# A change to a kernel

A Trainium2 kernel in raw Bass. Each change is traced through the code before it is run; then its result is given, and at the end why.

## The inputs

From the reference program:

~~~python
D_MODEL = 1024
BATCH = 1
SEQ = 1024
DEPTH = 2
DEC_BATCH = 8
DEC_SEQ = 4
PAST_LEN = 2048
PAGE_SIZE = 128
N_EVEN = (DEPTH + 1) // 2
N_ODD = DEPTH // 2
W_CONV = D_MODEL // 2
CONV_WIDTH = 31
N_HEADS = 8
HEAD_DIM = 64
KV_HEADS = 2
GROUP = N_HEADS // KV_HEADS
W_ATTN = N_HEADS * HEAD_DIM
KV_W = 2 * KV_HEADS * HEAD_DIM
CMP_STRIDE = 16
CMP_BLOCK = 2 * CMP_STRIDE
SEL_BLOCK = 64
N_SEL = 16
WINDOW = 512
Q_BLOCK = 128
W_POOL = D_MODEL
POOL_WINDOWS = (2, 4, 8, 16)
N_POOL_GROUPS = 4
POOL_GROUP_W = W_POOL // N_POOL_GROUPS
POOL_MAX = 16
LN_EPS = 1e-5
NEG_INF = -1e30
SEL_FORCE = 1e9
DEEPNORM_ALPHA = (2 * DEPTH) ** 0.25
DEEPNORM_BETA = (8 * DEPTH) ** -0.25
EVEN_SPLITS = (W_CONV, W_CONV, W_CONV, W_ATTN, KV_W, KV_W, KV_W, 3 * N_HEADS, W_ATTN)
E_IN = 3 * W_CONV + 2 * W_ATTN + 3 * KV_W + 3 * N_HEADS
kernel_name = 'hybrid_conv_nsa_pool_decoder_step'
~~~

The reference program's inputs, by name, type and shape:

~~~text
x_prompt: float32 [1, 1024, 1024]
x_sample: float32 [8, 4, 1024]
cache_kv_cmp: float32 [1, 160, 128, 2, 2, 64]
cache_kv_sel: float32 [1, 160, 128, 2, 2, 64]
state_win_kv: float32 [1, 8, 512, 2, 2, 64]
state_conv: float32 [1, 8, 30, 512]
state_pool: float32 [1, 8, 15, 1024]
page_table: int32 [8, 16]
w_in_even: float32 [1, 1024, 3352]
w_cmp: float32 [1, 32, 2, 2, 64]
conv_w: float32 [1, 31, 512]
conv_b: float32 [1, 512]
conv_ln_g: float32 [1, 512]
conv_ln_b: float32 [1, 512]
w_out_even: float32 [1, 1024, 1024]
w_in_odd: float32 [1, 1024, 2048]
w_pool_grp: float32 [1, 4, 256, 256]
pool_scale: float32 [1, 1024]
w_out_odd: float32 [1, 1024, 1024]
ln_g: float32 [2, 1024]
ln_b: float32 [2, 1024]
~~~

## The kernel

This version passes the check below. Parts that the changes do not touch are left out, as marked.

~~~python
from contextlib import ExitStack
import numpy as np
import concourse.bass as bass
from concourse import mybir
F32 = mybir.dt.float32
F32R = mybir.dt.float32r
BF16 = mybir.dt.bfloat16
I32 = mybir.dt.int32
ALU = mybir.AluOpType
ACT = mybir.ActivationFunctionType
AX = mybir.AxisListType.X
P = 128
D = 1024
SEQ = 1024
DB, DS = 8, 4
NSAMP = DB * DS
T = SEQ + NSAMP
CH = T // 3
KT = D // P
NTT = SEQ // P + 1
WC = 512
CW = 31
HD = 64
GROUP = 4
PAST, PAGE = 2048, 128
NPG = PAST // PAGE
CSTR = 16
NCP = SEQ // CSTR - 1
NCS = (PAST + DS) // CSTR - 1
# ... lines 30 to 33 left out
WIN = 512
# ... lines 35 to 43 left out
VW = PMAX - 1 + SEQ
VS = PMAX - 1 + DS
# ... lines 46 to 48 left out
PAIRS = (0, 5, 5, 5, 5, 3, 3, 3, 3)
# ... lines 50 to 58 left out
def program(nc, x_prompt, x_sample, cache_kv_cmp, cache_kv_sel, state_win_kv, state_conv, state_pool, page_table,
# ... lines 60 to 63 left out
    with ctx:
# ... lines 65 to 67 left out
        def at(name, shape, dt, off):
            return nc.alloc_sbuf_tensor_at(name, shape, dt, offset=base + off)
# ... lines 70 to 74 left out
        PS = ctx.enter_context(nc.psum_tensor("PS", [P, 8, 512], F32))
# ... lines 76 to 83 left out
        Y = at("Y", [P, 4, T], F32, 147936)
# ... lines 85 to 99 left out
        def const(name, shape, dt=F32):
# ... lines 101 to 104 left out
        ident = const("ident", [P, P])
# ... lines 106 to 108 left out
        ULAST_AT = cur[0]
# ... lines 110 to 118 left out
        VC = at("VC", [64, P], F32, ULAST_AT)
# ... lines 120 to 153 left out
        TM = at("TM", [P, NTT, 768], F32, 164832)
# ... lines 155 to 232 left out
        s_rowt, s_rowc, s_rowst, s_winst, s_tap0 = sems("s_rowt", "s_rowc", "s_rowst", "s_winst", "s_tap0")
# ... lines 234 to 426 left out
        def dve_program(v):
# ... lines 428 to 514 left out
            TAPS = [(pair, t, i) for pair in range(2) for t in range(1, CW) for i in (2 * pair, 2 * pair + 1)]
            done = [0]
            def taps(n):
                for c in range(done[0], min(done[0] + n, len(TAPS))):
                    pair, t, i = TAPS[c]
# ... lines 520 to 550 left out
            for c in range(3):
                v.wait_ge(s_mean, c + 1)
                cols = slice(c * CH, c * CH + CH)
# ... lines 554 to 556 left out
            for c in range(3):
                cols = slice(c * CH, c * CH + CH)
# ... lines 559 to 566 left out
        def pe_program(pe):
# ... lines 568 to 607 left out
            def first(c, kks):
# ... lines 609 to 653 left out
            def one(m, between=()):
                pe.wait_ge(s_wl, m + 1)
                pe.wait_ge(s_ev, m + 1)
                pairs = PAIRS[m] if m < len(PAIRS) else 0
# ... lines 658 to 720 left out
            for n in range(5):
# ... lines 722 to 725 left out
                else:
                    if n == 3:
                        pe.wait_ge(s_stdc, 2)
                    for t in range(2):
                        for a in range(2):
                            ins = pe.transpose(PS[:, 3 + n, (2 * t + a) * P:(2 * t + a) * P + P], KV[:, 3 + 2 * a, tok(2 * n + t)],
                                               ident[:, :])
                ins.then_inc(s_tmt, 1)
            pe_late(pe)
        (s_sc, s_nm, s_exp, s_rc, s_scl, s_tpt, s_pted, s_ptea, s_pv, s_om, s_oh, s_ol) = sems(
# ... lines 736 to 743 stand in the diff
        CMPB, SELBR, WINB = 0, 1, 2
        UNITS = [(qt, gp, br) for qt in (3, 2, 1, 0, 4, 5, 6, 7) for gp in range(2) for br in (SELBR, WINB, CMPB)]
        NP = 2 * len(UNITS)
        NO = 2 * (SEQ // P)
        QBD = at("QBD", [P, DB, 32], F32, 122496)
# ... lines 749 to 753 left out
        WM4 = SE[:, 15:19]
        EMX, ENM, EDN, ERC = (SE[:, 27 + 4 * i:31 + 4 * i] for i in range(4))
# ... lines 756 to 774 stand in the diff
                return PTS[:, n:n + k, :] if n < 8 else TM[:, n - 8:n - 8 + k, 256:384]
            return PTW[:, n - 16:n - 16 + k, :] if n < 18 else TM[:, 8, P * (n - 18):P * (n - 18 + k)].rearrange("p (j r) -> p j r", j=k)
        def window(b):
            return TM[:, 4 * (b % 2):4 * (b % 2) + 4, 0:256]
        (s_qbd, s_gr, s_wc0, s_wc1, s_cnm, s_cex, s_pcn, s_rank, s_snm, s_eex, s_ern, s_esc, s_pvb,
         s_xf, s_xe) = sems(
            "s_qbd", "s_gr", "s_wc0", "s_wc1", "s_cnm", "s_cex", "s_pcn", "s_rank", "s_snm", "s_eex",
            "s_ern", "s_esc", "s_pvb", "s_xf", "s_xe")
        s_wc = [s_wc0, s_wc1]
        s_ring = sems("s_ring0", "s_ring1")
        (s_pvq,) = sems("s_pvq")
        def key_tiles(u):
            qt, _, br = UNITS[u]
            return {SELBR: list(range(qt + 1)), WINB: list(range(max(0, qt - 4), qt + 1)), CMPB: [0]}[br]
        def nkeys(u):
            return NCP if UNITS[u][2] == CMPB else P * len(key_tiles(u))
# ... lines 791 to 797 stand in the diff
            if br == CMPB:
                return mask_cmp[:, 56 - 8 * qt:56 - 8 * qt + NCP]
            if br == WINB and qt >= 4:
                return MASKW[:, :]
            return MASKC[:, SEQ - n:SEQ]
        NB = 4
        row_bank, row_waits, holder, nxt = [], [], {}, 0
        for j in range(2 * NP):
            n = banks_each(j // 4)
            nxt = (nxt + n - 1) // n * n % NB
            row_waits.append(max(holder.get(nxt + i, -1) for i in range(n)))
            row_bank.append(nxt)
            for i in range(n):
# ... lines 811 to 942 stand in the diff
                return s_cex, 2
            return s_xe, filled[x] - (filled[x] > filled[("csc",)])
        def scores_of(p, h):
            u, b0 = p // 2, row_bank[2 * p + h]
# ... lines 947 to 954 stand in the diff
            return slice(64 * pair, 64 * pair + 64)
# ... lines 956 to 974 stand in the diff
                    pe.wait_ge(*emptied(BANK7[filled[x] - 2]))
            def sample(x):
                if x[0] == "csc":
# ... lines 978 to 982 left out
                    ins.then_inc(s_xf, 1)
                elif x[0] == "gs":
# ... lines 985 to 989 left out
                    ins.then_inc(s_xf, 1)
                elif x[0] == "pct":
                    bank7_free(x)
                    pe.wait_ge(s_pcn, 4)
                    for a in range(2):
# ... lines 995 to 1015 stand in the diff
                    for n, keys in enumerate((KV[:, 2, SEQ:T], KV[:, 4, SEQ:T])):
                        for b in range(4 * x[1], 4 * x[1] + 4):
                            ins = pe.matmul(PS[rows_of(b), 7, n * NSAMP:n * NSAMP + NSAMP], QBD[:, b, :], keys, start=True, stop=True)
# ... lines 1019 to 1038 stand in the diff
                        for i in range(2):
                            pe.wait_ge(s_wc[i], 16 * (3 * a + 3))
                    four = range(4 * a, 4 * a + 4)
# ... lines 1042 to 1064 left out
                    ins.then_inc(s_pvb if part == PV_PARTS - 1 else s_pvq, 1)
                elif x[0] == "ot":
                    bank7_free(x)
                    pe.transpose(PS[:, 7, 0:P], OS[:, x[1], :], ident[:, :]).then_inc(s_xf, 1)
            pe.wait_ge(s_ev, 2 + NM + 1)
            values_from = next(p for p in range(NP) if max(row_bank[2 * p:2 * p + 2]) + banks_each(p // 2) > 3)
            for ev in order["PE"]:
                if ev == ("S", values_from):
                    values_copied(pe)
                if ev[0] == "S":
                    p = ev[1]
                    u = p // 2
                    qt, gp, br = UNITS[u]
                    g = 2 * gp + p % 2
                    k0, nk = P * key_tiles(u)[0], nkeys(u)
                    for b in range(0, nk, 512):
                        w = min(512, nk - b)
# ... lines 1082 to 1127 stand in the diff
                    act.wait_ge(s_cnm, 1)
                    for a in range(2):
                        act.activation(PC[:, a, 0:NCS], PS[:, 7, a * P:a * P + NCS], ACT.Exp, bias=ENM[:, a:a + 1], scale=SCALE,
                                       accum_out=EDN[:, a:a + 1]).then_inc(s_cex, 1)
                elif x[0] == "sexp":
                    _, a, k = x
                    act.wait_ge(s_snm, a + 1)
# ... lines 1135 to 1161 stand in the diff
                    act_out_weights(act, 0, (ev[1],))
                else:
                    sample(ev)
        def dve_attention(v, link):
            def recip(p):
                c = stat(p, 0)
                d = DEN[:, c:c + 2]
                v.wait_ge(s_exp, 2 * p + 2)
# ... lines 1170 to 1172 left out
            def lowest(out, in0, mask, acc):
                return v.tensor_tensor_reduce(out=out, in0=in0, in1=mask, scale=-SCALE, scalar=1e27, op0=ALU.add, op1=ALU.min,
                                              accum_out=acc)
            def sample(x):
                if x[0] == "cmax":
                    v.wait_ge(s_xf, filled[("csc",)])
# ... lines 1179 to 1199 left out
                elif x[0] == "rank":
                    _, a, n = x
# ... lines 1202 to 1228 left out
                elif x[0] == "take":
# ... lines 1230 to 1236 left out
                    if x[0] == "sc":
                        i = x[2]
                        lowest(SS[:, i * 512:i * 512 + 512].rearrange("p (j n) -> p j n", j=4),
                               PS[:, 7, :].rearrange("p (j n) -> p j n", j=4),
                               M128[:, a, :].unsqueeze(1).to_broadcast([P, 4, P]), LOW[:, i:i + 1]).then_inc(s_xe, 1)
                    elif x[0] == "scw":
# ... lines 1243 to 1245 left out
                        lowest(SW[r, 0:WIN], PS[r, 7, :], MASKC[r, 0:WIN], LOW[r, 5:6]).then_inc(s_xe, 1)
                    elif x[0] == "new":
                        lowest(SS[:, PAST:], PS[:, 7, 0:NSAMP], NEWM[:, a, :], LOW[:, 4:5])
                        lowest(SW[:, WIN:], PS[:, 7, NSAMP:2 * NSAMP], NEWM[:, a, :], LOW[:, 6:7]).then_inc(s_xe, 1)
                    else:
                        for h in range(2):
                            hb = HD * h
                            o = BG[hb:hb + HD, :, SEQ + 16 * a:SEQ + 16 * a + 16].rearrange("p g (b t) -> p b g t", t=DS)
                            src = PS[hb:hb + HD, 7, 0:P].rearrange("p (b h g t) -> p b h g t", b=4, h=2, g=GROUP)[:, :, h]
                            ins = v.tensor_tensor(o, src, o, ALU.mult)
                        ins.then_inc(s_xe, 1)
            v.wait_ge(s_masks, 1)
# ... lines 1258 to 1273 stand in the diff
                    i = ev[1]
                    v.wait_ge(s_ah, i + 1)
                    v.tensor_tensor(XL[:, i, :], Y[:, i, :], XHf[:, i, :], ALU.subtract).then_inc(s_al, 1)
                elif ev[0] == "queries":
                    dve_queries(v, link)
                elif ev[0] == "wol":
                    v.wait_ge(s_pvq, PV_PARTS)
# ... lines 1281 to 1285 left out
            v.wait_ge(s_om, NO)
# ... lines 1287 to 1308 left out
        def pool_attention(po, link):
            def gather(a, q):
# ... lines 1311 to 1316 left out
            for ev in order["POOL"]:
                if ev[0] == "C":
# ... lines 1319 to 1321 left out
                    qt, gp, br = UNITS[u]
                    po.wait_ge(s_rc, p + 1)
                    for h in range(2):
                        c = (GROUP * h + 2 * gp + p % 2) * 3 + br
                        x = probs(u, 2 * (p % 2) + h, 0, nkeys(u))
                        po.tensor_scalar(x, x, RCP[:, stat(p, h):stat(p, h) + 1], GTOK[:, qt, c:c + 1], ALU.mult, ALU.mult)\
                            .then_inc(s_scl, 1)
                elif ev[0] == "sscale":
                    _, a, i = ev
                    x = (SS, SW)[i]
                    po.wait_ge(s_ern, a + 1)
                    po.wait_ge(s_scl, 2 * scaled_pairs)
                    po.tensor_scalar(x[:, :], x[:, :], ERC[:, 2 + i:3 + i], GR[:, a, 1 + i:2 + i], ALU.mult, ALU.mult)\
                        .then_inc(s_esc, 1)
                    po.wait_ge(s_esc, 2 * a + i + 1)
                elif ev[0] == "prep":
                    pool_prep(po, link)
                elif ev[0] == "gather":
                    _, a, q = ev
# ... lines 1341 to 1347 stand in the diff
                        po.wait_ge(s_al, 4)
                    gather(a, q % 4)
                elif ev[0] == "cast":
# ... lines 1351 to 1353 left out
                    po.tensor_copy(XH[:, i, :], Y[:, i, :]).then_inc(s_ah, 1)
                elif ev[0] == "wol":
                    po.wait_ge(s_pvq, PV_PARTS)
                    pool_out_weight(po, 0, ev[1])
        def sp_windows(sp, pair):
            for b in (2 * pair, 2 * pair + 1):
# ... lines 1360 to 1366 stand in the diff
                if a == 0:
                    sp.wait_ge(s_pvq, 4)
                    sp_windows(sp, 2)
        def dve_queries(v, link):
            v.wait_ge(s_tmt, 5)
            link(v.memset(QBD[:, :, :], 0.0))
            for h in range(2):
                hb = HD * h
# ... lines 1375 to 1377 left out
        def dve_prep(v, link):
# ... lines 1379 to 1384 left out
            new = NEWM[:, :, :].rearrange("p a (b t) -> p (a b) t", t=DS)
            link(v.tensor_tensor(new, new, NM4.unsqueeze(1).to_broadcast([P, 2 * DB, DS]), ALU.add))
        (s_prep,) = sems("s_prep")
        def pool_prep(po, link):
# ... lines 1389 to 1391 left out
            new = NEWM[:, :, :].rearrange("p a (b t) -> p a b t", t=DS)
# ... lines 1393 to 1406 left out
        def dve_join(v):
            def low(tt):
# ... lines 1409 to 1423 left out
        R = [at("R0", [P, 3, D], F32, 134144), at("R1", [P, 3, D], F32, 139520)]
# ... lines 1425 to 1443 left out
        def sp_out_loads(sp, layer):
            s = OUT
            def rows():
# ... lines 1447 to 1525 left out
            po.tensor_tensor(WOL[:, kk, :], raw_out(layer, kk), WOH[:, kk, :].bitcast(F32), ALU.subtract).then_inc(OUT["wol"], 1)
# ... lines 1527 to 1568 left out
        def pe_out(pe, layer):
            s = OUT
            def turn(tt):
                n = ntok(TILES[tt])
                wait_out(pe, layer, "aff", tt + 1)
                if tt >= 2:
                    wait_out(pe, layer, "xl", 2 * (tt - 1))
                for hf in range(2):
                    for j in range(4):
                        ins = pe.transpose(PS[:, 4 + 2 * (tt % 2) + hf, j * P:j * P + n],
                                           R[layer][0:n, tt % 3, (4 * hf + j) * P:(4 * hf + j + 1) * P], ident[0:n, 0:n])
                    ins.then_inc(s["xt"], 1)
# ... lines 1581 to 1689 left out
        V = at("V", [P, KT, VW + DB * VS], F32, 67584)
# ... lines 1691 to 1992 left out
def kernel(**inputs):
# ... lines 1994 to 1997 left out
    for name in _INS:
        a = np.ascontiguousarray(inputs[name])
        arrays["in_" + name] = a
        args.append(nc.dram_tensor("in_" + name, a.shape, mybir.dt.from_np(a.dtype), kind="ExternalInput").ap())
    for i, shape in enumerate(_OUTS):
        args.append(nc.dram_tensor(f"out_{i}", shape, F32, kind="ExternalOutput").ap())
# ... lines 2004 to 2006 left out
~~~

## The check

Each version is built for the chip and then run in the instruction-level simulator with its race detector on. The run must end, and the outputs must be finite and agree with the reference within bounds. A version can fail by a data race, a semaphore race, a deadlock, NaN or inf, wrong values, a read of memory that it has not written, or a refusal by the build. The simulator fills memory that was never written with NaN and refuses most reads of bytes that still belong to an earlier tile.

## Change 1, to the kernel above

~~~diff
--- before.py
+++ after.py
@@ -736,8 +736,8 @@
             "s_sc", "s_nm", "s_exp", "s_rc", "s_scl", "s_tpt", "s_pted", "s_ptea", "s_pv", "s_om", "s_oh", "s_ol")
         PRS = at("PRS", [P, GROUP, SEQ], F32, 16896)
         PRW = at("PRW", [P, GROUP, WIN + P], F32, 50688)
-        PRC = at("PRC", [P, GROUP, 64], F32, 60928)
-        PT = [at(f"PT{i}", [P, 512], F32, o) for i, o in enumerate((61952, 64000, 123520))]
+        PRC = [at(f"PRC{x}", [P, 64], F32, o) for x, o in enumerate((67072, 67328, 126112, 126368))]
+        PT = [at("PT0", [P, 2, 512], F32, 60928), at("PT1", [P, 2, 14624], F32, 65024)]
         MASKC = at("MASKC", [P, SEQ], BF16, 202976)
         MASKW = at("MASKW", [P, WIN + P], BF16, 205024)
         NMX, DEN, RCP = (STAT[:, 12 * i:12 * i + 12] for i in range(3))
@@ -756,19 +756,19 @@
         EDN2 = SE[:, 44:45]
         TI = at("TI", [P, 8], I32, 125824)
         NEWM = at("NEWM", [P, 2, NSAMP], F32, 125856)
-        PTN = at("PTN", [NSAMP, 2, P], F32, 66048)
         LOW = at("LOW", [P, 8], F32, 126624)
         GSM = at("GSM", [P, P], F32, 192480)
         LT = at("LT", [P, NFREE, NFREE], F32, 114048)
         RG = at("RG", [P, NFREE, NFREE], F32, 192480)
         RE = at("RE", [P, NFREE, NFREE], F32, 196096)
         RING = at("RING", [P, 2, 4, 1024], F32, 126720)
-        KTS = [at(f"KTS{i}", [P, 512], F32, o) for i, o in enumerate((114048, 116096, 101376, 103424))]
+        KTS = [at(f"KTS{i}", [P, 2, 512], F32, o) for i, o in enumerate((114048, 101376))]
         SS = at("SS", [P, PAST + NSAMP], F32, 192480)
         SW = at("SW", [P, WIN + NSAMP], F32, 200800)
         PTS = at("PTS", [P, 8, P], F32, 159488)
         PTW = at("PTW", [P, 2, P], F32, 163584)
         M128, PC, PTC, OS = (TM[:, 2 * i:2 * i + 2, 512:640] for i in range(4))
+        PTN = TM[0:NSAMP, 8, 256:768].rearrange("p (j r) -> p j r", j=2)[:, :, 0:P]
         M32, CNT, SCR = (TM[:, 2 * i:2 * i + 2, 256:288] for i in range(3))
         def turned(n, k):
             if n < 16:
@@ -791,7 +791,9 @@
         def banks_each(u):
             return -(-nkeys(u) // 512)
         def probs(u, x, k0, n):
-            return {SELBR: PRS, WINB: PRW, CMPB: PRC}[UNITS[u][2]][:, x, k0:k0 + n]
+            if UNITS[u][2] == CMPB:
+                return PRC[x][:, k0:k0 + n]
+            return {SELBR: PRS, WINB: PRW}[UNITS[u][2]][:, x, k0:k0 + n]
         def mask_of(u):
             qt, _, br = UNITS[u]
             n = nkeys(u)
@@ -811,132 +813,186 @@
                 holder[nxt + i] = j
             nxt = (nxt + n) % NB
         TURNS = [(u, i) for u in range(len(UNITS)) for i in range(len(key_tiles(u)))]
-        unit_last_turn = {u: t for t, (u, i) in enumerate(TURNS)}
+        PAIRED = []
+        for q in range(0, len(UNITS), 3):
+            ts = [t for t, (u, i) in enumerate(TURNS) if q <= u < q + 3]
+            PAIRED += [ts[k:k + 2] for k in range(0, len(ts), 2)]
+        last_turn = {TURNS[t][0]: k for k, ts in enumerate(PAIRED) for t in ts}
         PV_PARTS = 6
-        todo = {e: {} for e in ("PE", "DVE", "ACT", "POOL")}
-        def step(engine, kind, what, ns, *after):
-            todo[engine].setdefault(kind, []).append((what, ns, [x for x in after if x]))
+        PE_END, SOON, FREED = 210, 140, 60
+        BY_ROWS, WHOLE, BY_QUARTERS, BY_HALVES = "64 rows", "128 by 128", "32 columns", "64 columns"
+        SWITCH, NEAR = 150, 100
+        SCALE_NS = {63: 430, 128: 446, 256: 670, 384: 712, 512: 945, 640: 874, 768: 978, 896: 1087, 1024: 1194}
+        todo, about = {e: {} for e in ("PE", "DVE", "ACT", "POOL")}, {}
+        def step(engine, kind, what, ns, *after, mode=None):
+            todo[engine].setdefault(kind, []).append(what)
+            about[what] = (engine, kind, ns, [x for x in after if x], mode)
+        def turn(kind, what, blocks, after, copied):
+            step("PE", kind, what, 62 * blocks, *after, mode=BY_ROWS)
+            step("ACT", "P", ("ACT", what), 120 + 60 * blocks, (what, PE_END), *copied)
+            step("DVE", "P", ("DVE", what), 130 + 70 * blocks, (what, PE_END), *copied)
         for p in range(NP):
             u, n = p // 2, nkeys(p // 2)
-            step("PE", "S", ("S", p), 120 + 1.8 * n, *{("E", w // 2, w % 2) for w in row_waits[2 * p:2 * p + 2] if w >= 0})
+            step("PE", "S", ("S", p), max(10 + 1.67 * n, 160), *{(("M", w // 2, w % 2), SOON) for w in row_waits[2 * p:2 * p + 2] if w >= 0},
+                 mode=BY_ROWS)
             for h in range(2):
-                step("DVE", "M", ("M", p, h), 110 + 1.06 * n, ("S", p))
-                step("ACT", "E", ("E", p, h), 250 + 0.84 * n, ("M", p, h), ("T", unit_last_turn[u - 3]) if u >= 3 else None)
-            step("DVE", "R", ("R", p), 170 if UNITS[u][2] != CMPB else 450, ("E", p, 1))
-            step("POOL", "C", ("C", p), 660 + 1.7 * n, ("R", p))
-        for t, (u, i) in enumerate(TURNS):
-            step("PE", "T", ("T", t), 520, ("C", 2 * u), ("C", 2 * u + 1), ("P", t - 2) if t >= 2 else None)
-            step("PE", "V", ("V", t), 550, ("P", t), ("O", u // 3 - 1) if u % 3 == 0 and i == 0 and u else None)
+                step("DVE", "M", ("M", p, h), 120 + 1.05 * n, (("S", p), PE_END), (("T", last_turn[u - 3]), FREED) if u >= 3 else None)
+                step("ACT", "E", ("E", p, h), 280 + 0.84 * n, (("M", p, h), 195))
+            step("DVE", "R", ("R", p), 165 if UNITS[u][2] != CMPB else 460, (("E", p, 1), SOON))
+            step("POOL", "C", ("C", p), 2 * SCALE_NS[n] - 60, (("R", p), 100))
+        for k, ts in enumerate(PAIRED):
+            u = TURNS[ts[-1]][0]
+            turn("T", ("T", k), 4 * len(ts), ((("C", 2 * u), 160), (("C", 2 * u + 1), 160)), ((("V", k - 2), FREED),) if k >= 2 else ())
+            fresh = TURNS[ts[0]][1] == 0 and TURNS[ts[0]][0] % 3 == 0
+            step("PE", "V", ("V", k), 420 * len(ts), (("ACT", ("T", k)), SOON), (("DVE", ("T", k)), SOON),
+                 (("O", u // 3 - 1), SOON) if fresh and k else None, mode=BY_HALVES)
         for n in range(NO):
-            step("DVE", "O", ("O", n), 420, ("V", unit_last_turn[3 * n + 2]))
+            step("DVE", "O", ("O", n), 420, (("V", last_turn[3 * n + 2]), PE_END))
         step("DVE", "Q", ("queries",), 1800)
         for i in range(4):
-            step("POOL", "A", ("cast", i), 1030)
-            step("DVE", "H", ("H", i), 1250, ("cast", i))
-        RANK_LAG = 1000
+            step("POOL", "A", ("cast", i), 1290)
+            step("DVE", "H", ("H", i), 1690, (("cast", i), 100))
         BANK7 = []
         bank7 = [None]
-        def fill(x, ns, *after):
-            step("PE", "X", x, ns, bank7[0], *after)
+        def fill(x, ns, *after, mode=BY_QUARTERS):
+            step("PE", "X", x, ns, bank7[0], *after, mode=mode)
             if x[0] != "pv" or x[2] == PV_PARTS - 1:
                 BANK7.append(x)
         def take(engine, x, ns, *after):
-            step(engine, "X", ("take", x), ns, x, *after)
-            bank7[0] = ("take", x)
-        fill(("csc",), 1200, ("queries",))
-        step("DVE", "X", ("cmax",), 800, ("csc",))
-        step("ACT", "X", ("cexp",), 750, ("cmax",))
-        bank7[0] = ("cexp",)
-        step("DVE", "X", ("cnorm",), 800, ("cexp",))
-        fill(("gs",), 800, ("cnorm",))
-        take("DVE", ("gs",), 1400)
-        fill(("pct",), 400, ("take", ("gs",)))
-        take("ACT", ("pct",), 450)
+            step(engine, "X", ("take", x), ns, (x, PE_END), *after)
+            bank7[0] = (("take", x), SOON)
+        def copied(x):
+            return (("ACT", x), SOON), (("DVE", x), SOON)
+        fill(("csc",), 430, (("queries",), SOON))
+        step("DVE", "X", ("cmax",), 900, (("csc",), PE_END))
+        step("ACT", "X", ("cexp",), 750, (("cmax",), 100))
+        bank7[0] = (("cexp",), SOON)
+        step("DVE", "X", ("cnorm",), 900, (("cexp",), 100))
+        fill(("gs",), 440, (("cnorm",), SOON), mode=WHOLE)
+        take("DVE", ("gs",), 1500)
+        fill(("pct",), 220, (("take", ("gs",)), SOON), mode=WHOLE)
+        take("ACT", ("pct",), 380)
         step("POOL", "X", ("gather", 0, 0), 5000)
         step("POOL", "X", ("prep",), 3300)
-        step("POOL", "X", ("gather", 0, 1), 5000, ("H", 3))
-        step("DVE", "X", ("prep2",), 1000, ("prep",))
+        step("POOL", "X", ("gather", 0, 1), 5000, (("H", 3), 100))
+        step("DVE", "X", ("prep2",), 1100, (("prep",), 130))
         for a in range(2):
             for n in range(6):
-                step("DVE", "X", ("rank", a, n), 1050 if n < 5 else 450, ("prep",),
-                     ("late", ("rank", a, n - 1) if n else ("rank", 0, 5), RANK_LAG) if a or n else None)
+                step("DVE", "X", ("rank", a, n), 1090 if n < 5 else 700, (("prep",), 130))
+        KT_READ = []
+        def kt_before(x):
+            reads = [y for y in KT_READ if x[3] in y[1] and y[2] < KT_ORDER.index(x)]
+            return reads[-1][0] if reads else None
+        KT_ORDER = []
         for a in range(2):
-            four = range(4 * a, 4 * a + 4)
-            def key_tile(b, i):
-                fill(("kt", b, i), 520, ("late", ("gather", a, i), 7500) if i < 4 else ("late", ("kt", four[1], 4), 6000) if b in four[2:]
-                     else ("late", ("pv", 0, 3), 6000) if a else None)
-                take("ACT", ("kt", b, i), 600, ("rank", 1, 5))
+            def key_tiles_turned(i, pair):
+                x = ("kt", a, i, pair)
+                KT_ORDER.append(x)
+                held = kt_before(x)
+                turn("K", x, 8, [(("gather", a, i), 7500) if i < 4 else (("kt", a, 4, 0), 6000) if pair else (("pv", 0, 3), 6000) if a else None],
+                     ((("rank", 1, 5), 130), (held, FREED) if held else None))
+            def scores_read(x, pairs):
+                KT_READ.append((x, pairs, len(KT_ORDER)))
             def window_scores(pair):
-                for b in four[2 * pair:2 * pair + 2]:
-                    key_tile(b, 4)
-                fill(("scw", a, pair), 1000)
-                take("DVE", ("scw", a, pair), 920)
+                key_tiles_turned(4, pair)
+                fill(("scw", a, pair), 860, *copied(("kt", a, 4, pair)))
+                scores_read(("scw", a, pair), (pair,))
+                take("DVE", ("scw", a, pair), 1000)
             window_scores(0)
             for i in range(4):
-                for b in four:
-                    key_tile(b, i)
+                for pair in range(2):
+                    key_tiles_turned(i, pair)
                 if i < 2:
-                    step("POOL", "X", ("gather", a, i + 2), 5000, ("kt", four[3], i))
-                fill(("sc", a, i), 1100)
-                take("DVE", ("sc", a, i), 770)
+                    step("POOL", "X", ("gather", a, i + 2), 5000, (("kt", a, i, 1), 260))
+                fill(("sc", a, i), 860, *copied(("kt", a, i, 0)), *copied(("kt", a, i, 1)))
+                scores_read(("sc", a, i), (0, 1))
+                take("DVE", ("sc", a, i), 700)
                 if i == 2:
                     window_scores(1)
-            fill(("new", a), 500)
-            take("DVE", ("new", a), 550)
-            step("DVE", "X", ("low", a), 330)
+            fill(("new", a), 200)
+            take("DVE", ("new", a), 500)
+            step("DVE", "X", ("low", a), 330, (("take", ("new", a)), 0))
             for k in range(3):
-                step("ACT", "X", ("sexp", a, k), 1100 if k < 2 else 920, ("low", a))
-            step("DVE", "X", ("srec", a), 400, ("sexp", a, 2))
+                step("ACT", "X", ("sexp", a, k), 1162 if k < 2 else 920, (("low", a), 100))
+            step("DVE", "X", ("srec", a), 420, (("sexp", a, 2), 150))
             for k in range(2):
-                step("POOL", "X", ("sscale", a, k), 810 if k else 2080, ("srec", a))
-            for i in range(6):
-                fill(("pt", a, i), 550 if i < 5 else 250, ("sscale", a, i // 4))
-                take("ACT", ("pt", a, i), 600)
+                step("POOL", "X", ("sscale", a, k), 810 if k else 2080, (("srec", a), 100))
+            for i in range(3):
+                turn("K", ("pt", a, i), 8 if i < 2 else 6, [(("sscale", a, i // 2), 160)],
+                     ((("pv", 0, PV_PARTS - 1), FREED),) if a else ())
             for k in range(PV_PARTS):
-                fill(("pv", a, k), (2000, 1080, 1080, 600, 1080, 1080)[k],
-                     ("late", ("gather", a, k), 7500) if k > 3 else ("late", ("pv", a, 0), 6000) if k == 3 else None)
+                fill(("pv", a, k), (1700, 880, 880, 450, 880, 880)[k],
+                     (("gather", a, k), 7500) if k > 3 else (("pv", a, 0), 6000) if k == 3 else None,
+                     *([y for i in range(3) for y in copied(("pt", a, i))] if k == 0 else ()))
                 bank7[0] = None
                 if k in (1, 2):
-                    step("POOL", "X", ("gather", a, 3 + k), 5000, ("pv", a, k))
+                    step("POOL", "X", ("gather", a, 3 + k), 5000, (("pv", a, k), 260))
                 if k in (4, 5) and a == 0:
-                    step("POOL", "X", ("gather", 1, k - 4), 5000, ("pv", a, k))
-            take("DVE", ("pv", a, PV_PARTS - 1), 250)
-            fill(("ot", a), 200)
+                    step("POOL", "X", ("gather", 1, k - 4), 5000, (("pv", a, k), 260))
+            take("DVE", ("pv", a, PV_PARTS - 1), 300)
+            fill(("ot", a), 110, mode=WHOLE)
             take("DVE", ("ot", a), 450)
         for kk in range(4):
-            step("ACT", "W", ("woh", kk), 1060, ("S", NP - 1), ("late", ("pv", 1, 4 if kk > 1 else 0), 6000))
-            step("DVE" if kk % 2 else "POOL", "W", ("wol", kk), 1100 if kk % 2 else 2700, ("woh", kk))
+            step("ACT", "W", ("woh", kk), 1060, (("S", NP - 1), 100), (("pv", 1, 4 if kk > 1 else 0), 6000))
+            step("DVE" if kk % 2 else "POOL", "W", ("wol", kk), 1330 if kk % 2 else 2730, (("woh", kk), 100))
         for tt in range(2):
-            step("PE", "Y", ("Y", tt), 5200, ("wol", 3), ("wol", 2), ("E", NP - 1, 1))
-        URGENT = {"PE": "SXTVY", "DVE": "PRMOQHXW", "ACT": "PXEW", "POOL": "CXAW"}
-        HANDOVER = 130
+            step("PE", "Y", ("Y", tt), 5540, (("wol", 3), SOON), (("wol", 2), 160), (("M", NP - 1, 1), SOON), mode=WHOLE)
+        behind = {x: [] for x in about}
+        for x, (_, _, _, after, _) in about.items():
+            for y, lag in after:
+                behind[y].append((x, lag))
+        for e in todo:
+            for kind in todo[e]:
+                for x, y in zip(todo[e][kind], todo[e][kind][1:]):
+                    if kind != "P":
+                        behind[x].append((y, 0))
+        remains, ready = {}, [x for x in about if not behind[x]]
+        missing = {x: len(behind[x]) for x in about}
+        ahead = {x: [] for x in about}
+        for x in about:
+            for y, _ in behind[x]:
+                ahead[y].append(x)
+        while ready:
+            x = ready.pop()
+            remains[x] = about[x][2] + max([0] + [lag + remains[y] for y, lag in behind[x]])
+            for y in ahead[x]:
+                missing[y] -= 1
+                if not missing[y]:
+                    ready.append(y)
+        assert len(remains) == len(about)
+        PREFER = {("ACT", "E"): -11000, ("ACT", "W"): -49000, ("DVE", "H"): -49000, ("DVE", "M"): -44000, ("DVE",
+                  "P"): 41000, ("DVE", "R"): -24000, ("DVE", "X"): 20000, ("PE", "K"): 22000, ("PE", "T"): 9000,
+                  ("PE", "V"): -71000, ("PE", "X"): -92000, ("POOL", "A"): -36000}
         order = {e: [] for e in todo}
-        now, end, copies, copier = dict.fromkeys(todo, 0), {}, {"DVE": [], "ACT": []}, []
-        while any(todo[e][k] for e in todo for k in todo[e]) or copies["DVE"] or copies["ACT"]:
+        now, end, turned_last, pe_mode = dict.fromkeys(todo, 0), {}, [None], WHOLE
+        while any(todo[e][k] for e in todo for k in todo[e]):
             first = None
             for e in todo:
-                for rank, kind in enumerate(URGENT[e]):
-                    if kind == "P":
-                        if not copies[e]:
-                            continue
-                        t = copies[e][0]
-                        what, ns, after = ("P", t), 690 if e == "DVE" else 600, [("T", t)] + ([("V", t - 3)] if t >= 3 else [])
-                    elif todo[e].get(kind):
-                        what, ns, after = todo[e][kind][0]
-                    else:
-                        continue
-                    if all((x[1] if x[0] == "late" else x) in end for x in after):
-                        begin = max([now[e]] + [end[x[1]] + x[2] if x[0] == "late" else end[x] + HANDOVER for x in after])
-                        if first is None or (begin, rank if e == first[2] else -1) < first[:2]:
-                            first = (begin, rank, e, kind, what, ns)
-            begin, _, e, kind, what, ns = first
-            now[e] = end[what] = begin + ns
-            order[e].append(what)
-            (copies[e] if kind == "P" else todo[e][kind]).pop(0)
-            if kind == "T":
-                free = {c: max(now[c], end[what]) + ns * (1 + len(copies[c])) for c, ns in (("DVE", 690), ("ACT", 600))}
-                copier.append(min(("ACT", "DVE"), key=free.get))
-                copies[copier[-1]].append(what[1])
+                may = []
+                for kind, line in todo[e].items():
+                    for x in line[:1] if kind != "P" else [y for y in line if y[1] == turned_last[0]]:
+                        _, _, ns, after, mode = about[x]
+                        after = list(after)
+                        if e == "PE" and kind in "TK" and turned_last[0]:
+                            after += copied(turned_last[0])
+                        if all(y in end for y, _ in after):
+                            begin = max([now[e] + (SWITCH if mode != pe_mode and e == "PE" else 0)] + [end[y] + lag for y, lag in after])
+                            may.append((begin, remains[x] + PREFER.get((e, kind), 0), kind, x))
+                if not may:
+                    continue
+                soonest = min(may)[0]
+                begin, _, kind, x = max([m for m in may if m[0] <= soonest + NEAR], key=lambda m: m[1] - m[0])
+                if first is None or soonest < first[0]:
+                    first = (soonest, begin, e, kind, x)
+            _, begin, e, kind, x = first
+            now[e] = end[x] = begin + about[x][2]
+            order[e].append(x)
+            todo[e][kind].remove(x)
+            if e == "PE":
+                pe_mode = about[x][4]
+                if kind in "TK":
+                    turned_last[0] = x
+        turn_no = {x: n for n, x in enumerate([x for x in order["PE"] if x[0] in ("T", "kt", "pt")])}
         filled = {x: n + 1 for n, x in enumerate(BANK7)}
         def emptied(x):
             if x == ("csc",):
@@ -947,8 +1003,6 @@
             return flat(PS[:, b0:b0 + banks_each(u), :])[:, 0:nkeys(u)]
         def stat(p, h):
             return 2 * (p % 6) + h
-        def evac_count(t):
-            return s_pted if copier[t] == "DVE" else s_ptea, copier[:t + 1].count(copier[t])
         def rows_of(b):
             return slice(32 * (b % 4), 32 * (b % 4) + 32)
         def pair_rows(pair):
@@ -956,19 +1010,32 @@
         def bank7_filled(x):
             return filled[x] - len([y for y in BANK7[:filled[x]] if y[0] == "pv"])
         def pe_attention(pe):
-            def values(t, u, i):
-                qt, gp, br = UNITS[u]
-                pe.wait_ge(*evac_count(t))
-                first = br == SELBR and i == 0
-                if first and u:
-                    pe.wait_ge(s_om, u // 3)
-                kt = key_tiles(u)[i]
-                for h in range(2):
-                    hb = HD * h
-                    v, rows = {SELBR: (TM[:, kt, 384 + hb:384 + hb + HD], P), WINB: (TM[:, kt, 640 + hb:640 + hb + HD], P),
-                               CMPB: (VC[0:NCP, hb:hb + HD], NCP)}[br]
-                    ins = pe.matmul(PS[hb:hb + HD, 6, 256 * gp:256 * gp + 256], v, PT[t % 3][0:rows, 256 * h:256 * h + 256],
-                                    start=first, stop=(br == CMPB))
+            def turn_free(x):
+                if turn_no[x]:
+                    pe.wait_ge(s_ptea, turn_no[x])
+                    pe.wait_ge(s_pted, turn_no[x])
+            def turn_halves(c, rows, x):
+                for a in range(2):
+                    half = slice(64 * a, 64 * a + 64)
+                    ins = pe.transpose(PS[0:rows, 4 + a, c:c + 64], x[half, :], ident[half, half])
+                return ins
+            def values(k):
+                x = ("T", k)
+                pe.wait_ge(s_ptea, turn_no[x] + 1)
+                pe.wait_ge(s_pted, turn_no[x] + 1)
+                for j, t in enumerate(PAIRED[k]):
+                    u, i = TURNS[t]
+                    qt, gp, br = UNITS[u]
+                    first = br == SELBR and i == 0
+                    if first and u:
+                        pe.wait_ge(s_om, u // 3)
+                    kt = key_tiles(u)[i]
+                    for h in range(2):
+                        hb = HD * h
+                        v, rows = {SELBR: (TM[:, kt, 384 + hb:384 + hb + HD], P), WINB: (TM[:, kt, 640 + hb:640 + hb + HD], P),
+                                   CMPB: (VC[0:NCP, hb:hb + HD], NCP)}[br]
+                        ins = pe.matmul(PS[hb:hb + HD, 6, 256 * gp:256 * gp + 256], v, PT[k % 2][0:rows, j, 256 * h:256 * h + 256],
+                                        start=first, stop=(br == CMPB))
                 ins.then_inc(s_pv, 1)
             def bank7_free(x):
                 if filled[x] > 1:
@@ -995,21 +1062,25 @@
                         ins = pe.transpose(PS[:, 7, a * P:a * P + P], PC[:, a, :], ident[:, :])
                     ins.then_inc(s_xf, 1)
                 elif x[0] == "kt":
-                    _, b, i = x
-                    bank7_free(x)
-                    if i < 4:
-                        pe.wait_ge(s_ring[i % 2], 64 * (3 * (b // 4) + i // 2 + 1))
-                    else:
-                        pe.wait_ge(s_wc[b % 2], 16 * (3 * (b // 4) + b // 2 % 2 + 1))
-                    for c in range(4):
-                        k = RING[:, i % 2, b % 4, c * 256:c * 256 + P] if i < 4 else window(b)[:, c, 0:P]
-                        ins = pe.transpose(PS[:, 7, c * P:c * P + P], k, ident[:, :])
-                    ins.then_inc(s_xf, 1)
+                    _, a, i, pair = x
+                    turn_free(x)
+                    for j in range(2):
+                        b = 4 * a + 2 * pair + j
+                        if i < 4:
+                            pe.wait_ge(s_ring[i % 2], 64 * (3 * a + i // 2 + 1))
+                        else:
+                            pe.wait_ge(s_wc[j], 16 * (3 * a + pair + 1))
+                        for c in range(4):
+                            ins = turn_halves(256 * j + 64 * c, P, RING[:, i % 2, b % 4, c * 256:c * 256 + P] if i < 4 else window(b)[:, c, 0:P])
+                    ins.then_inc(s_tpt, 1)
                 elif x[0] in ("sc", "scw"):
                     bank7_free(x)
+                    for e in (s_ptea, s_pted):
+                        e_from = turn_no[("kt", x[1], 4, x[2])] if x[0] == "scw" else turn_no[("kt", x[1], x[2], 1)]
+                        pe.wait_ge(e, e_from + 1)
                     b0 = 4 * x[1] + (2 * x[2] if x[0] == "scw" else 0)
                     for b in range(b0, b0 + (2 if x[0] == "scw" else 4)):
-                        ins = pe.matmul(PS[rows_of(b), 7, :], QBD[:, b, :], KTS[b % 4][:, :], start=True, stop=True)
+                        ins = pe.matmul(PS[rows_of(b), 7, :], QBD[:, b, :], KTS[b // 2 % 2][:, b % 2, :], start=True, stop=True)
                     ins.then_inc(s_xf, 1)
                 elif x[0] == "new":
                     bank7_free(x)
@@ -1019,20 +1090,20 @@
                     ins.then_inc(s_xf, 1)
                 elif x[0] == "pt":
                     _, a, i = x
-                    bank7_free(x)
-                    pe.wait_ge(s_esc, 2 * a + i // 4 + 1)
-                    if i < 5:
-                        for c in range(4):
-                            p = SS[:, (4 * i + c) * P:(4 * i + c + 1) * P] if i < 4 else SW[:, c * P:c * P + P]
-                            ins = pe.transpose(PS[:, 7, P * c:P * c + P], p, ident[:, :])
-                    else:
-                        pe.transpose(PS[0:NSAMP, 7, 0:P], SS[:, PAST:PAST + NSAMP], ident[:, :])
-                        ins = pe.transpose(PS[0:NSAMP, 7, P:2 * P], SW[:, WIN:WIN + NSAMP], ident[:, :])
-                    ins.then_inc(s_xf, 1)
+                    turn_free(x)
+                    pe.wait_ge(s_esc, 2 * a + i // 2 + 1)
+                    for c in range(8 if i < 2 else 4):
+                        ins = turn_halves(64 * c, P, SS[:, (8 * i + c) * P:(8 * i + c + 1) * P] if i < 2 else SW[:, c * P:c * P + P])
+                    if i == 2:
+                        turn_halves(256, NSAMP, SS[:, PAST:PAST + NSAMP])
+                        ins = turn_halves(320, NSAMP, SW[:, WIN:WIN + NSAMP])
+                    ins.then_inc(s_tpt, 1)
                 elif x[0] == "pv":
                     _, a, part = x
                     if part == 0:
                         bank7_free(("pv", a, PV_PARTS - 1))
+                        pe.wait_ge(s_ptea, turn_no[("pt", a, 2)] + 1)
+                        pe.wait_ge(s_pted, turn_no[("pt", a, 2)] + 1)
                     if part > 3:
                         pe.wait_ge(s_ring[part - 4], 64 * (3 * a + 3))
                     if part == 3:
@@ -1082,46 +1153,68 @@
                         for h in range(2):
                             hb, j = HD * h, 2 * p + h
                             if b == 0 and row_waits[j] >= 0:
-                                pe.wait_ge(s_exp, row_waits[j] + 1)
+                                pe.wait_ge(s_nm, row_waits[j] + 1)
                             keys = {SELBR: KV[hb:hb + HD, 2, :], WINB: KV[hb:hb + HD, 4, :], CMPB: KCT[hb:hb + HD, 0, :]}[br]
                             ins = pe.matmul(PS[:, row_bank[j] + b // 512, 0:w], Q[hb:hb + HD, g, tok(qt)],
                                             keys[:, k0 + b:k0 + b + w], start=True, stop=True)
                             if b + w == nk:
                                 ins.then_inc(s_sc, 1)
                 elif ev[0] == "T":
-                    t = ev[1]
-                    u, i = TURNS[t]
-                    pe.wait_ge(s_scl, 4 * u + 4)
-                    cols = NCP if UNITS[u][2] == CMPB else P
-                    if t >= 2:
-                        pe.wait_ge(*evac_count(t - 2))
-                    for h in range(2):
-                        for gl in range(2):
-                            c = 256 * h + P * gl
-                            ins = pe.transpose(PS[0:cols, 4 + t % 2, c:c + P], probs(u, 2 * gl + h, i * P, cols), ident[:, :])
+                    pe.wait_ge(s_scl, 4 * TURNS[PAIRED[ev[1]][-1]][0] + 4)
+                    turn_free(ev)
+                    for j, t in enumerate(PAIRED[ev[1]]):
+                        u, i = TURNS[t]
+                        cols = NCP if UNITS[u][2] == CMPB else P
+                        for h in range(2):
+                            for gl in range(2):
+                                ins = turn_halves(256 * j + 64 * (2 * h + gl), cols, probs(u, 2 * gl + h, i * P, cols))
                     ins.then_inc(s_tpt, 1)
                 elif ev[0] == "V":
-                    values(ev[1], *TURNS[ev[1]])
+                    values(ev[1])
                 elif ev[0] == "Y":
-                    pe.wait_ge(s_exp, 2 * NP)
+                    pe.wait_ge(s_nm, 2 * NP)
                     pe_out_part(pe, 0, ev[1], range(FIRST_KK))
                 else:
                     sample(ev)
-        def evacuate_turn(eng, copy, t, sem):
-            u = TURNS[t][0]
-            eng.wait_ge(s_tpt, t + 1)
-            if t >= 3:
-                eng.wait_ge(s_pv, t - 2)
-            rows = NCP if UNITS[u][2] == CMPB else P
-            copy(PT[t % 3][0:rows, :], PS[0:rows, 4 + t % 2, :]).then_inc(sem, 1)
+        def evacuate_turn(eng, copy, x, a, sem):
+            n = turn_no[x]
+            eng.wait_ge(s_tpt, n + 1)
+            def half(out, c, rows=P):
+                k = out.shape[1]
+                return copy(out[:, :, 64 * a:64 * a + 64], PS[0:rows, 4 + a, c:c + 64 * k].rearrange("p (k q) -> p k q", q=64))
+            if x[0] == "T":
+                if x[1] >= 2:
+                    eng.wait_ge(s_pv, x[1] - 1)
+                u = TURNS[PAIRED[x[1]][0]][0]
+                rows, k = NCP if UNITS[u][2] == CMPB else P, len(PAIRED[x[1]])
+                out = PT[x[1] % 2][0:rows, 0:k, 0:512].rearrange("p t (x a q) -> p t x a q", a=2, q=64)
+                ins = copy(out[:, :, :, a, :], PS[0:rows, 4 + a, 0:256 * k].rearrange("p (t x q) -> p t x q", t=k, q=64))
+            elif x[0] == "kt":
+                _, group, i, pair = x
+                eng.wait_ge(s_rank, 2)
+                used = kt_before(x)
+                if used:
+                    eng.wait_ge(s_xf, bank7_filled(used))
+                ins = half(KTS[pair][:, :, :].rearrange("p j (c r) -> p (j c) r", r=P), 0)
+            else:
+                _, group, i = x
+                if group:
+                    eng.wait_ge(s_pvb, group)
+                if i < 2:
+                    ins = half(turned(8 * i, 8), 0)
+                else:
+                    for k in range(2):
+                        half(turned(16 + 2 * k, 2), 128 * k)
+                    eng.wait_ge(s_winst, 16 * (1 + DB))
+                    ins = half(PTN, 256, NSAMP)
+            ins.then_inc(sem, 1)
         def act_attention(act):
             copy = lambda o, i: act.activation(o, i, ACT.Copy)
             def exponential(p, h):
                 u, c = p // 2, stat(p, h)
-                if u >= 3 and h == 0:
-                    act.wait_ge(s_tpt, unit_last_turn[u - 3] + 1)
+                x = probs(u, 2 * (p % 2) + h, 0, nkeys(u))
                 act.wait_ge(s_nm, 2 * p + h + 1)
-                act.activation(probs(u, 2 * (p % 2) + h, 0, nkeys(u)), scores_of(p, h), ACT.Exp, bias=NMX[:, c:c + 1],
+                act.activation(x, x, ACT.Exp, bias=NMX[:, c:c + 1],
                                scale=-1.0, accum_out=DEN[:, c:c + 1]).then_inc(s_exp, 1)
             def sample(x):
                 if x[0] == "cexp":
@@ -1135,27 +1228,14 @@
                     half = (PAST + NSAMP) // 2
                     t, i, total = ((SS[:, 0:half], 2, EDN[:, 2:3]), (SS[:, half:], 2, EDN2[:, :]), (SW[:, :], 3, EDN[:, 3:4]))[k]
                     act.activation(t, t, ACT.Exp, bias=ENM[:, i:i + 1], scale=-1.0, accum_out=total).then_inc(s_eex, 1)
-                elif x[0] == "take" and x[1][0] in ("pct", "kt", "pt"):
-                    x = x[1]
-                    act.wait_ge(s_xf, bank7_filled(x))
-                    if x[0] == "pct":
-                        ins = copy(PTC[:, :, :], PS[:, 7, 0:2 * P].rearrange("p (a r) -> p a r", a=2))
-                    elif x[0] == "kt":
-                        act.wait_ge(s_rank, 2)
-                        ins = copy(KTS[x[1] % 4][:, :], PS[:, 7, :])
-                    elif x[2] < 4:
-                        ins = copy(turned(4 * x[2], 4), PS[:, 7, :].rearrange("p (j r) -> p j r", j=4))
-                    elif x[2] == 4:
-                        for i in range(2):
-                            ins = copy(turned(16 + 2 * i, 2), PS[:, 7, 256 * i:256 * i + 256].rearrange("p (j r) -> p j r", j=2))
-                    else:
-                        ins = copy(PTN[:, :, :], PS[0:NSAMP, 7, 0:256].rearrange("p (j r) -> p j r", j=2))
-                    ins.then_inc(s_xe, 1)
+                elif x == ("take", ("pct",)):
+                    act.wait_ge(s_xf, bank7_filled(("pct",)))
+                    copy(PTC[:, :, :], PS[:, 7, 0:2 * P].rearrange("p (a r) -> p a r", a=2)).then_inc(s_xe, 1)
             for ev in order["ACT"]:
                 if ev[0] == "E":
                     exponential(*ev[1:])
                 elif ev[0] == "P":
-                    evacuate_turn(act, copy, ev[1], s_ptea)
+                    evacuate_turn(act, copy, ev[1], 0, s_ptea)
                 elif ev[0] == "woh":
                     if ev[1] == 0:
                         act.wait_ge(s_sc, 2 * NP)
@@ -1258,16 +1338,20 @@
             for ev in order["DVE"]:
                 if ev[0] == "M":
                     _, p, h = ev
+                    u = p // 2
+                    if u >= 3 and h == 0:
+                        v.wait_ge(s_tpt, turn_no[("T", last_turn[u - 3])] + 1)
                     v.wait_ge(s_sc, 2 * p + h + 1)
-                    lowest(scores_of(p, h), scores_of(p, h), mask_of(p // 2), NMX[:, stat(p, h):stat(p, h) + 1]).then_inc(s_nm, 1)
+                    lowest(probs(u, 2 * (p % 2) + h, 0, nkeys(u)), scores_of(p, h), mask_of(u), NMX[:, stat(p, h):stat(p, h) + 1])\
+                        .then_inc(s_nm, 1)
                 elif ev[0] == "R":
                     recip(ev[1])
                 elif ev[0] == "P":
-                    evacuate_turn(v, v.tensor_copy, ev[1], s_pted)
+                    evacuate_turn(v, v.tensor_copy, ev[1], 1, s_pted)
                 elif ev[0] == "O":
                     qt, gp, _ = UNITS[3 * ev[1]]
                     o = BG[:, 2 * gp:2 * gp + 2, tok(qt)]
-                    v.wait_ge(s_pv, unit_last_turn[3 * ev[1] + 2] + 1)
+                    v.wait_ge(s_pv, last_turn[3 * ev[1] + 2] + 1)
                     v.tensor_tensor(o, PS[:, 6, 256 * gp:256 * gp + 256].rearrange("p (g t) -> p g t", g=2), o, ALU.mult)\
                         .then_inc(s_om, 1)
                 elif ev[0] == "H":
@@ -1341,7 +1425,7 @@
                     if q >= 4:
                         po.wait_ge(s_pvq, 5 * a + q - 2)
                     elif q >= 2:
-                        po.wait_ge(s_xf, bank7_filled(("kt", 4 * a + 3, q - 2)))
+                        po.wait_ge(s_tpt, turn_no[("kt", a, q - 2, 1)] + 1)
                     elif a:
                         po.wait_ge(*((s_pvb, 1) if q else (s_pvq, 5)))
                     elif q:
@@ -1360,7 +1444,7 @@
                 sp.dma_start(window(b), state_win_kv[0, b].rearrange("(p k) x g d -> p k (x g d)", p=P)).then_inc(s_wc[b % 2], 16)
         def sp_windows_again(sp):
             for a in range(2):
-                sp.wait_ge(s_xf, bank7_filled(("kt", 4 * a + 1, 4)))
+                sp.wait_ge(s_tpt, turn_no[("kt", a, 4, 0)] + 1)
                 sp_windows(sp, 2 * a + 1)
                 sp.wait_ge(s_pvq, 5 * a + 1)
                 sp_windows(sp, 2 * a)
~~~

### Trace

1. The hunks in order.
 - Storage: `PRC` becomes four tensors, `PT` two, and `PTN` moves into `TM[0:NSAMP, 8, ...]`. `KTS` becomes two pair tensors at 114048 and 101376.
 - `probs`: indexes `PRC[x]`.
 - Scheduler: turns are paired, `kt` and `pt` leave bank 7 for banks 4 and 5, `kt_before` and `PREFER` are new, and the order comes from a new greedy list.
 - PE: `turn_free`, `turn_halves`, `values(k)`, `kt`, `sc`, `pt`, `pv`. The S wait goes from `s_exp` to `s_nm`.
 - ACT and DVE: each copies half of every turn (`s_ptea`, `s_pted`). M writes `probs` in SBUF, and E works in place.
 - POOL and SP: waits move from `s_xf` to `s_tpt`.

2. Do the addresses collide? `PRW` ends at 50688+10240=60928. `PT0` spans 60928 to 65024. `PT1` has rows of 14624*4=58496 bytes, so its two used parts are 65024..67072 and 123520..125568. `PRC` fills 67072..67584 and 126112..126624, between `NEWM` (end 126112) and `LOW` (126624). `QBD` ends at 123520. The named tensors fit. Lines 749 to 753 are left out, so other names there are not judged.

3. `PTN` takes columns 256:384 and 512:640 of tile 8. `turned(18, 2)` takes columns 0:256 of it, and the values read by `pv` presumably lie at 384 and 640. Nothing printed overlaps. The copy waits `s_winst` at 16*(1+DB)=144. The stores behind that semaphore are left out.

4. Are the half transposes legal? `x[half, :]` with `ident[half, half]` gives K=64 at row tile 0 or 64, output `PS[0:rows, 4 + a, c:c+64]`. Different row tiles go to different banks, as the Trainium skill's PSUM page requires. For `kt`, c=256*j+64*c runs 0..511, and `half` reads k=8 pieces of 64 into `[:, :, 64a:64a+64]`. For `pt` i=2, pieces 0..255 fill slots 16..19 and 256..383 fill `PTN`. Shapes agree.

5. A pair (WINB last tile, CMPB) is copied with rows=128 because `u` is the first unit's. Rows 63..127 of the CMPB part are old bank content, and `values` reads only `0:NCP` of it. Harmless.

6. S now waits `s_nm`. M moves the scores out of PSUM, so the bank is free after M. Could NMX at `stat(p)` (period 6) be overwritten before E(p-6)? M(p) for u>=3 waits `s_tpt` of T(last_turn[u-3]), and that T waited `s_scl` for at least 4*(u-3)+4, so E, R and C of pairs p-6 are done. The same wait frees `PRS`, `PRW` and `PRC`.

7. Turn counters: PE may issue a T or K only once both copies of `turned_last` are in the model's order, so ACT and DVE copy in turn order. `s_ptea` and `s_pted` each have one incrementing engine. T k>=2 waits `s_pv` k-1, meaning V k-2 is done. From one turn to the next, banks 4 and 5 are protected by `turn_free`.

8. What frees KTS? Its two slots are read by `scw` and `sc`, kind X, and rewritten by the copies of `kt`, kind K, now a separate PE line. The only guard is `used = kt_before(x)`, then `eng.wait_ge(s_xf, bank7_filled(used))`. `kt_before` keeps reads with `y[2] < KT_ORDER.index(x)`, and `scores_read` stores `len(KT_ORDER)`.
 - First trip, a=0: kt(0,4,0) gets index 0, then scw(0,0) is stored with 1. kt(0,0,0) gets index 1. 1 < 1 is false, so `reads` is empty and there is no wait on scw(0,0), which reads KTS[0].
 - Next: kt(0,0,1) is index 2, and sc(0,0) is stored with 3 and pairs (0,1). kt(0,1,0) is index 3. 3 < 3 is false. The result is scw(0,0), not sc(0,0). kt(0,1,1) is index 4 and gets sc(0,0) correctly.
 - Middle: after sc(0,2) (stored 7), kt(0,4,1) has index 7 and misses it, receiving sc(0,1). kt(0,3,0) at index 8 finds sc(0,2).
 - Group a=1 repeats this at its boundaries.
 So the kt immediately after each read misses that read.

9. Does another line close it? If sc(0,0) stands before kt(0,1,0) in the PE order, the matmuls finish before the transposes that raise `s_tpt`, since the tensor page says matmuls complete in program order, and the copy's `s_tpt` wait suffices. If kt(0,1,0) stands first, nothing orders the copy: PE's kt has only `turn_free` and ring waits, and ACT/DVE wait `s_tpt`, `s_rank` 2 and the earlier `s_xf`.

10. Which order does the list give? The model uses the same `kt_before` for `held`, and that only delays copies. After kt(0,0,1) is copied, sc(0,0) may begin at copy end+140 and so may kt(0,1,0), if its gather lag has passed. Both lie within NEAR=100, and the choice is by `remains + PREFER`: K carries +22000, X carries -92000, a gap of 114000. The K turn therefore wins unless a T wins first. After a T, PE can issue no T or K until its copies end and could take sc in that gap. T turns depend on C, about 2.6 us per unit of mostly two to five turns, so T is not always ready. For i=1 the gather lag (0,1) can have passed by the time the twelve rank steps are done, so K next to K is expected there. The same boundary recurs at i=1, 2 and for a=1, giving several chances.

11. When K goes first, ACT and DVE write KTS[0] with the next key tile while `sc` reads `KTS[b // 2 % 2]` for its group, without a semaphore between. This is a write against a PE read, unordered. Values would also be wrong if the copy won, but the race detector meets the access first.

12. Deadlock: the real waits printed follow the modelled edges, and a missing edge cannot make a cycle. Gather's new wait on `s_tpt` of kt(a,q-2,1) matches its step.

13. Weighing: storage, counters and PSUM uses close. The strict comparison in `kt_before` leaves the nearest reader of KTS unguarded, and the preference numbers push the next key turn ahead of the scores. The exact list cannot be fully computed by hand, which leaves some doubt. The forecast is a data race on KTS, with wrong scores behind it.

Verdict before the run: it fails with a data race (chance of passing: 20 in 100).

### Result

The version deadlocked.

~~~text
DeadlockException: Deadlock detected!
simulate(): machine quiescent with 25 timeline(s) still parked — deadlock:
  core 0 I-1553: parked on SemWait { wait: SyncWait { sync_type: semaphore, id: 169, ant_name: Some("s_nm"), wait_mode: sem_ge_imm, wait_value: Some(13), wait_reg: None }, receive_overhead_ns: 8 }
  core 0 I-277: parked on SemWait { wait: SyncWait { sync_type: semaphore, id: 197, ant_name: Some("s_pvq"), wait_mode: sem_ge_imm, wait_value: Some(1), wait_reg: None }, receive_overhead_ns: 0 }
  core 0 I-3136: parked on SemWait { wait: SyncWait { sync_type: semaphore, id: 193, ant_name: Some("s_xf"), wait_mode: sem_ge_imm, wait_value: Some(4), wait_reg: None }, receive_overhead_ns: 7 }
[cut]
~~~

## Trying a fix

The cut message shows waits for `s_nm` 13, `s_pvq` 1 and `s_xf` 4, without engine names. By value they fit E(6,0) on ACT, `sp_windows_again`, and DVE's take of `scw(0,0)`, the fourth fill of bank 7. The change's `turn` names its copies `("ACT", what)` and `("DVE", what)`; only their kind is "P". `order` stores names, yet both engine loops still test `ev[0] == "P"`. Copies therefore fall into `sample` and are dropped, so `s_ptea` and `s_pted` stay 0. PE cannot pass `turn_free` for a second turn or issue `scw(0,0)`. Both tests must use the stored names; these two lines suffice. Separately, step 8's strict comparison in `kt_before` leaves the nearest KTS reader unguarded, so it becomes `<=`, in model and waits together.

~~~diff
--- before.py
+++ after.py
@@ -882,5 +882,5 @@
         KT_READ = []
         def kt_before(x):
-            reads = [y for y in KT_READ if x[3] in y[1] and y[2] < KT_ORDER.index(x)]
+            reads = [y for y in KT_READ if x[3] in y[1] and y[2] <= KT_ORDER.index(x)]
             return reads[-1][0] if reads else None
         KT_ORDER = []
@@ -1235,5 +1235,5 @@
                 if ev[0] == "E":
                     exponential(*ev[1:])
-                elif ev[0] == "P":
+                elif ev[0] == "ACT":
                     evacuate_turn(act, copy, ev[1], 0, s_ptea)
                 elif ev[0] == "woh":
@@ -1347,5 +1347,5 @@
                 elif ev[0] == "R":
                     recip(ev[1])
-                elif ev[0] == "P":
+                elif ev[0] == "DVE":
                     evacuate_turn(v, v.tensor_copy, ev[1], 1, s_pted)
                 elif ev[0] == "O":
~~~

Each turn now gets one ACT copy and one DVE copy in the listed order, so both counters rise and PE goes on. With `<=`, each KTS copy waits for the last scores that read its pair; the list carries the same edge, so it adds no cycle. The copies have never been emitted before, so an access pattern, a `PTN` or bank 4 and 5 hazard resting on left-out lines could still show. A pass is more likely than not. Chance of passing: 77 in 100.

The patched version passed the check.

The run confirms that the patched version passes the whole check; it was not run on a chip. The patch cures the fault: the copies are now emitted, and the change stays whole. "these two lines suffice" is not shown, since no run tested them without `<=`. That hunk gives up only the overlap of a KTS copy with scores still reading its pair. The fall-through to `sample(ev)` still accepts unknown names silently and could be mended.

## Why change 1 failed

The deciding rule comes from the code: a semaphore that nothing increments never meets its wait. The only printed increments of `s_ptea` and `s_pted` stand in `evacuate_turn`. Before the change the scheduler built the name as `("P", t)`, which the same dispatch test matched, so every copy was emitted. A chip would hang too.

The trace in hindsight. Step 12 went wrong: "the real waits printed follow the modelled edges, and a missing edge cannot make a cycle." It compared waits with model edges and never checked that every modelled event is emitted. No cycle is needed; an absent increment is enough. Step 7 likewise took the copies as running on ACT and DVE from their place in the model's order, and said that each semaphore has one incrementing engine, where neither had any. It also put the `s_pv` wait on the PE turn: the code has it in `evacuate_turn`, so it belongs to the copies and was not emitted either. Step 1 read "each copies half of every turn" in the same way. Step 13 said that the counters close and forecast a data race; the two copy counters never rose, and the run deadlocked. Setting `step("ACT", "P", ("ACT", what), ...)` beside `if ev[0] == "P"` would have shown it.

The strict `<` found in step 8 is a real gap in the guard, and the patched version has `<=`. Its race was never run: the failing version emitted no copy into `KTS`, and the patched version closes the gap. Whether the printed preferences put a key turn ahead of `sc`, as step 10 expected, stays unshown. Its "mostly two to five turns" per unit is also wrong: counted in tiles, only 22 of the 48 units have two to five, and pairing leaves fewer turns than tiles. One case under step 8's "each read" is harmless: kt(0,3,0), straight after scw(0,1), needs no guard from it, since that read covers only pair 1, and kt(0,3,1) at index 9 finds it.

To carry over. When a change renames the events of a generated schedule, match the first element of every event tuple against each emitter's dispatch test, including a fallback that silently accepts anything. Then confirm that enough increments are actually emitted for each awaited count.
